# A change to a kernel

A Trainium2 kernel in raw Bass. Each change is traced through the code before it is run; then its result is given, and at the end why.

## The inputs

From the reference program:

~~~python
D_MODEL = 1024
BATCH = 1
SEQ = 256
DEPTH = 2
DEC_BATCH = 8
DEC_SEQ = 1
PAST_LEN = 2048
PAGE_SIZE = 128
D_A = D_MODEL // 2
H_A = 4
DK_A = D_A // H_A
DV_A = D_A // H_A
D_B = D_MODEL // 2
NB_B = 4
BS_B = D_B // NB_B
CONV_W = 4
RG_C = 8.0
H_C = 4
D_C = D_MODEL // 2
DK_C_TOT = D_MODEL // 4
DK_C = DK_C_TOT // H_C
DV_C = D_C // H_C
GATE_RANK = 16
GLA_TAU = 16.0
CHUNK = 64
FFN_DIM = 2816
N_SUB = 3
EPS = 1e-6
IN_SPLITS = (D_A, D_A, D_A, D_A, D_B, D_B, DK_C_TOT, DK_C_TOT, D_C, D_C, GATE_RANK, D_MODEL, D_MODEL, D_MODEL)
N_IN = sum(IN_SPLITS)
kernel_name = 'hybrid_hgrn2_rglru_gla_macaron_adaln_step'
_drawn_inputs = setup_inputs
def setup_inputs(seed: int = 0) -> dict:
    key = jax.random.key(seed)
    ks = iter(jax.random.split(key, 40))
    nrm = lambda shape, s: s * jax.random.normal(next(ks), shape, jnp.float32)
    a0 = jax.random.uniform(next(ks), (DEPTH, D_B), jnp.float32, minval=0.9, maxval=0.999)
    return {
        'x_prompt': nrm((BATCH, SEQ, D_MODEL), 1.0),
        'x_sample': nrm((DEC_BATCH, DEC_SEQ, D_MODEL), 1.0),
        'c_prompt': nrm((BATCH, D_MODEL), 1.0),
        'c_sample': nrm((DEC_BATCH, D_MODEL), 1.0),
        'state_hgrn': nrm((DEPTH, DEC_BATCH, H_A, DK_A, DV_A), 1.0),
        'state_conv': nrm((DEPTH, DEC_BATCH, CONV_W - 1, D_B), 1.0),
        'state_rglru': nrm((DEPTH, DEC_BATCH, D_B), 0.5),
        'state_gla': nrm((DEPTH, DEC_BATCH, H_C, DK_C, DV_C), 1.0),
        'w_ada': nrm((DEPTH, D_MODEL, N_SUB * 3 * D_MODEL), D_MODEL ** -0.5),
        'b_ada': nrm((DEPTH, N_SUB * 3 * D_MODEL), 0.02),
        'norm_gain': 1.0 + nrm((DEPTH, N_SUB, D_MODEL), 0.02),
        'w_ffn_in': nrm((DEPTH, 2, D_MODEL, 2 * FFN_DIM), D_MODEL ** -0.5),
        'w_ffn_out': nrm((DEPTH, 2, FFN_DIM, D_MODEL), FFN_DIM ** -0.5),
        'w_in': nrm((DEPTH, D_MODEL, N_IN), D_MODEL ** -0.5),
        'hgrn_lb_logits': nrm((DEPTH, D_A), 0.1),
        'hgrn_norm': 1.0 + nrm((DEPTH, DV_A), 0.02),
        'conv_w': nrm((DEPTH, CONV_W, D_B), CONV_W ** -0.5),
        'conv_b': nrm((DEPTH, D_B), 0.02),
        'rg_wa': nrm((DEPTH, NB_B, BS_B, BS_B), BS_B ** -0.5),
        'rg_ba': nrm((DEPTH, D_B), 0.02),
        'rg_wx': nrm((DEPTH, NB_B, BS_B, BS_B), BS_B ** -0.5),
        'rg_bx': nrm((DEPTH, D_B), 0.02),
        'rg_lambda': jnp.log(a0) - jnp.log1p(-a0),
        'gla_w_alpha': nrm((DEPTH, GATE_RANK, DK_C_TOT), GATE_RANK ** -0.5),
        'gla_b_alpha': nrm((DEPTH, DK_C_TOT), 0.02),
        'gla_norm': 1.0 + nrm((DEPTH, DV_C), 0.02),
        'w_br_a': nrm((DEPTH, D_A, D_MODEL), D_A ** -0.5),
        'w_br_b': nrm((DEPTH, D_B, D_MODEL), D_B ** -0.5),
        'w_br_c': nrm((DEPTH, D_C, D_MODEL), D_C ** -0.5),
        'w_out': nrm((DEPTH, D_MODEL, D_MODEL), D_MODEL ** -0.5),
        'final_norm': 1.0 + nrm((D_MODEL,), 0.02),
    }
def setup_inputs(seed=0):
    import zlib
    import numpy as np
    out = dict(_drawn_inputs(seed))
    spreads = {}
    factors = {'hgrn_norm': 4.955,
     'conv_b': 2.745,
     'rg_ba': 8.0,
     'rg_bx': 7.784,
     'gla_b_alpha': 4.283,
     'gla_norm': 5.151,
     'final_norm': 2.765}
    for name, (base, spread) in spreads.items():
        noise = np.random.default_rng([zlib.crc32(name.encode()), seed]).standard_normal(out[name].shape)
        drawn = base * np.exp(spread * noise) if base else spread * noise
        out[name] = __import__('jax').numpy.asarray(drawn.astype(out[name].dtype))
    for name, factor in factors.items():
        out[name] = (out[name] * factor).astype(out[name].dtype)
    return out
~~~

## The kernel

This version passes the check below. Parts that the changes do not touch are left out, as marked.

~~~python
import concourse.bass as bass
from concourse import mybir
from contextlib import ExitStack
F = mybir.dt.float32
FR = mybir.dt.float32r
I32 = mybir.dt.int32
ACT = mybir.ActivationFunctionType
ALU = mybir.AluOpType
P = 128
D = 1024
KT = D // P
T, NB = 256, 8
NT = T + NB
NL = 2
# ... lines 15 to 21 left out
OUT_K = (8, 8, 6)
# ... lines 23 to 30 left out
ADA_BLOCKS = [(0, 0), (0, 1)]
ADA_FIRST = {}
def plan_ada():
    for l in range(NL):
# ... lines 35 to 41 stand in the diff
            for n, place in enumerate(places[:2 * len(blocks)]):
                ADA_FIRST[(l, stage, place)] = 8 * len(ADA_BLOCKS) + 4 * n
# ... lines 44 to 59 left out
PE_AT = dict(ca=1, alpha=3, A_vT=13, A_sT=14, C_sT=30, C_vT=(32, 34), A_out=48, C_out=56, A_kT=60, A_S=63, C_kT=66,
             C_S=68, tailT=75, kv=(18, 22, 36, 40, 44, 50), so=(20, 24, 38, 42, 46, 52))
# ... lines 62 to 82 left out
MIX = mixer_units()
# ... lines 84 to 90 stand in the diff
        e = "A" if what in BY_ACT else "V"
        if kind in ("in", "out"):
            out.append((e, what, j, u))
        elif kind == "rg":
# ... lines 95 to 100 stand in the diff
EV_IN, EV_OUT, EV_MIX = "AV" * FT, "V" * KT, "".join(g[0] for g in MG)
# ... lines 102 to 105 left out
def ev_count(e, g):
# ... lines 107 to 116 stand in the diff
          conv_b, rg_wa, rg_ba, rg_wx, rg_bx, rg_lambda, gla_w_alpha, gla_b_alpha, gla_norm, w_br_a,
          w_br_b, w_br_c, w_out, final_norm, y_p, y_s, hg_p, hg_s, cv_p, cv_s, rl_p, rl_s, gl_p, gl_s):
    ctx = ExitStack()
    with ctx:
        def sem(name):
            return ctx.enter_context(nc.semaphore(name))
        def sb(name, shape, dt=F, c=ctx):
            return c.enter_context(nc.sbuf_tensor(name, shape, dt))
# ... lines 125 to 130 left out
        tmp = sb("tmp", [P, KT, NT])
        mod = sb("mod", [P, 72, 9])
        Gs = sb("Gs", [P, KT, 9])
        gate = sb("gate", [P, KT, 9])
        par_all = sb("par_all", [P, NL, NPAR])
# ... lines 136 to 144 left out
        sc = {"A": sb("scA", [P, H, 384]), "C": sb("scC", [P, H, 384])}
        VTA = sb("VTA", [P, 2, 512])
        st = sb("st", [P, 2, NB, P])
        kvT = {"A": sb("kvTA", [P, 2, 256]), "C": sb("kvTC", [P, 2, 192])}
        selS = sb("selS", [P, 4])
        qs = sb("qs", [P, 6, 32])
        soT = sb("soT", [P, 512])
# ... lines 152 to 154 left out
        cbuf = sb("cbuf", [P, 4, 32])
# ... lines 156 to 166 left out
        yH = sb("yH", [P, 12, NT], FR, c=c2)
        yL = sb("yL", [P, 12, NT], FR, c=c2)
        B = {"A": sb("bA", [P, 4, NT], c=c2), "C": sb("bC", [P, 2, NT], c=c2)}
        Q = {"A": sb("qA", [P, 4, NT], c=c2), "C": sb("qC", [P, 2, NT], c=c2)}
        K = {"A": sb("kA", [P, 4, NT], c=c2), "C": sb("kC", [P, 2, NT], c=c2)}
        V = {"A": sb("vA", [P, 4, NT], c=c2), "C": sb("vC", [P, 4, NT], c=c2)}
        GT = {"A": sb("gA", [P, 4, NT], c=c2), "C": sb("gC", [P, 4, NT], c=c2)}
        ca = sb("ca", [P, NT], c=c2)
        XB = sb("XB", [P, 8, NT], c=c2)
        X = {"A": sb("xA", [P, 2, 4, NT], c=c2), "C": sb("xC", [P, 2, 2, NT], c=c2)}
        sg = sb("sg", [P, 2, NT], c=c2)
        flat = lambda t_: t_[:, :, :].rearrange("p k t -> p (k t)")
        O = {"A": Q["A"], "C": V["C"]}
        VT = {"A": VTA, "C": flat(V["A"])[:, 0:D].rearrange("p (t n) -> p t n", t=2)}
        KTT = {"A": flat(K["A"])[:, 0:D].rearrange("p (t n) -> p t n", t=2),
               "C": flat(K["C"])[:, 0:512].rearrange("p (t n) -> p t n", t=2)}
# ... lines 183 to 185 left out
        vblk = [X["A"][:, 0].rearrange("p k t -> p (k t)")[:, n * 512:(n + 1) * 512] for n in range(2)]
# ... lines 187 to 189 left out
        BK = [ctx.enter_context(nc.psum_tensor(f"bank{i}", [P, 512], F)) for i in range(8)]
        AUX = BK[4:]
# ... lines 192 to 195 left out
        evac = {"A": sem("evac_act"), "V": sem("evac_dve")}
        PER = {}
        S = {}
        def event(name, per=1):
            S[name], PER[name] = sem(name), per
        for name, per in (
# ... lines 202 to 210 left out
                ("conv", 1), ("conv_hi", 1), ("conv_lo", 1), ("rg_mm", 6), ("rg_arg", 1), ("rg_tanh", 1), ("rg_nt", 1),
                ("rg_sqrt", 1), ("yb", 1), ("yb_hi", 1), ("yb_lo", 1), ("tailT", 1), ("tail_evac", 1), ("xb_free", 1),
# ... lines 213 to 219 stand in the diff
                ("mrg", 8), ("g_tanh", 12), ("m_hi", 8), ("m_lo", 8)):
            event(name, per)
        st_in = [sem(f"st_in{i}") for i in range(2)]
# ... lines 223 to 237 left out
        def wait(eng, name, L, i=0):
            eng.wait_ge(S[name], L * PER[name] + i + 1)
        def bc(ap, shape):
            return ap.broadcast_to(shape)
# ... lines 242 to 292 left out
        def mm3(out, s, col, rh, rl, start, stop):
            a, b = whi[:, s, col:col + P], wlo[:, s, col:col + P]
            nc.tensor.matmul(out, a, rh, start=start, stop=False)
            nc.tensor.matmul(out, a, rl, start=False, stop=False)
            return nc.tensor.matmul(out, b, rh, start=False, stop=stop)
        def st_in_count(i):
            return 16 * (i // 2 + 1 + (1 if i >= 4 else 0))
        def evacuated(eng, L, what, j):
            group_done(eng, L, "mix", GI[(what, j)])
# ... lines 302 to 375 left out
        def _(pe):
# ... lines 377 to 393 left out
            def ada_units(n0, count):
                for n in range(n0, n0 + count):
                    b, kt = n // 8, n % 8
# ... lines 397 to 404 stand in the diff
                        last = mm(ps[32 * j:32 * j + 32, 0:256].rearrange("p (b i) -> p b i", i=32),
                                  cst[:, kt], src[:, j], start=(kt == 0), stop=(kt == KT - 1))
# ... lines 407 to 472 left out
            def level(L, br, li):
                m = LEVELS[li]
                if li:
                    wait(pe, br + "_up", L, li - 1)
                    wait(pe, br + "_sc", L, li - 1)
# ... lines 478 to 481 left out
                else:
                    wait(pe, "C_f", L)
                    evacuated(pe, L, "ck", 1)
                    wait(pe, "C_z", L)
                    wait(pe, "A_sTe", L)
                for tile in range(2):
                    if m == 128 and tile == 1:
                        continue
                    for h in range(H):
# ... lines 491 to 494 left out
                        k_, q_ = K[br][rows_, j, s0:s0 + P], Q[br][rows_, j, t0:t0 + P]
                        n = P if m in (0, 128) else 64
                        if br == "A":
                            bank, col = (tile, h * P) if m == 0 else (0, tile * 256 + h * n)
                        else:
                            bank, col = 2 + h % 2, (h // 2 * 2 + tile) * n if m < 128 else h // 2 * n
# ... lines 501 to 510 left out
            def sample_T(L, br):
# ... lines 512 to 514 left out
                for p_ in range(2):
                    for g in range(4):
                        rows_ = slice(0, P) if br == "A" else slice(64 * (g // 2), 64 * (g // 2) + 64)
                        h = 2 * p_ + g // 2
                        k_ = K[br][rows_, h if br == "A" else p_, NT - 32:NT]
# ... lines 520 to 524 left out
            def outputs(L, br):
                wait(pe, br + "_sc", L, 8)
                if br == "A":
                    wait(pe, "A_vTe", L)
                    wait(pe, "soe", L, 4)
                else:
                    wait(pe, "C_vTe", L, 1)
                base = 0 if br == "A" else 2
                for h in range(H):
                    o = AUX[base + h // 2][:, (h % 2) * T:(h % 2 + 1) * T]
                    v0, v1 = (VT[br][:, t, h * P:(h + 1) * P] for t in range(2))
# ... lines 536 to 538 left out
            def kend_T(L, br):
# ... lines 540 to 545 left out
                last.then_inc(S[br + "_kT"], 1)
            def final_state(L, br):
                wait(pe, br + "_kTe", L)
                dk = P if br == "A" else 64
                base = 0 if br == "A" else 2
                for h in range(H):
                    for t in range(2):
# ... lines 553 to 581 stand in the diff
                    wait(pe, "A_qs", L)
                if i == 4:
                    wait(pe, "C_qs", L)
                for e in range(1 if br == "A" else 2):
# ... lines 586 to 592 stand in the diff
                wait(pe, br + "_sq", L)
# ... lines 594 to 597 left out
            def head_spread(L, br, pair):
# ... lines 599 to 603 left out
                for e in range(2):
                    r_ = 32 * (2 * pair + e)
# ... lines 606 to 608 left out
            def mixer(L):
                g = [0]
                def take_bank():
                    if g[0] == 0:
                        before_stage(pe, L, "mix")
# ... lines 614 to 620 stand in the diff
                    last = tr(AUX[0][:, j * 32 + 24:j * 32 + 32], hrow[:, j * P:(j + 1) * P], ident[0:8, 0:8])
                last.then_inc(S["rowsT"], 1)
                for u, (kind, what, j) in enumerate(MIX):
                    n = unit(L, "mix", u)
# ... lines 625 to 631 stand in the diff
                            last = mm3(ps, s, k * P, hH[:, k], hL[:, k], k == 0, k == KT - 1)
# ... lines 633 to 650 stand in the diff
                            last = mm3(ps, s, k * P, yH[:, k], yL[:, k], k == 0, k == KT - 1)
# ... lines 652 to 671 left out
                    for t in range(2):
                        if u == PE_AT["C_vT"][t]:
                            if t == 0:
                                wait(pe, "C_sTe", L)
                            else:
                                wait(pe, "C_vTe", L, 0)
                            values_T(L, "C", t, 1).then_inc(S["C_vT"], 1)
                    for br in "AC":
                        for li in range(9):
                            if u == PE_LV[br][li]:
# ... lines 682 to 690 stand in the diff
                        if u == HEAD_AT[br]["ms"]:
# ... lines 692 to 844 left out
        def _(act):
            def a(out, in_, func, **k):
                return nc.scalar.activation(out, in_, func, **k)
# ... lines 848 to 866 left out
            def A_(ins):
                ins.then_inc(act_seq, 1)
                seq[0] += 1
            def own(L):
                act.wait_ge(act_seq, seq[0])
# ... lines 872 to 922 left out
                    apply_norm(l, sub)
# ... lines 924 to 930 stand in the diff
                    "mc": (ACT.Tanh, lambda j: gate_c[j]),
                }
                for u, (kind, what, j) in enumerate(MIX):
                    n_unit = unit(L, "mix", u)
                    split_hi(act, n_unit + LOOK)
                    for n, (e, w, t, ug) in enumerate(MG):
# ... lines 937 to 944 left out
                        if w == "bx" and t == 0:
                            wait(act, "ca_mm", L)
# ... lines 947 to 950 left out
                        if w == "mc" and t < 2:
                            evacuated(act, L, "brb", 6 + t)
# ... lines 953 to 959 stand in the diff
                        if w == "bx":
                            a(tmp[:, t], BK[n % 3][:, 0:NT], ACT.Identity, scale=par_all[:, L, PC["convw"] + 12 + t:PC["convw"] + 13 + t],
                              bias=par_all[:, L, PC["convb"] + t:PC["convb"] + t + 1])
                        a(dst(t), BK[n % 3][:, 0:NT], fn, **kw).then_inc(evac["A"], 1)
                    if what in ("q", "cg", "ag"):
# ... lines 965 to 967 left out
# ... lines 968 to 973 stand in the diff
# ... lines 974 to 976 left out
                        a(x1, x1, ACT.Ln, bias=1.0).then_inc(S["A_ln"], 1)
                    if u == 6:
# ... lines 979 to 982 left out
                        a(c1_, c1_, ACT.Ln, bias=1.0).then_inc(S["C_ln"], 1)
# ... lines 984 to 1000 left out
                    if u == PE_AT["A_sT"] + 1:
                        wait(act, "A_sT", L)
                        a(kvT["A"][:, :, :].rearrange("p j n -> p (j n)"), AUX[2][:, :], ACT.Copy).then_inc(S["A_sTe"], 1)
                    if u == PE_AT["C_sT"] + 1:
                        wait(act, "C_sT", L)
                        a(kvT["C"][:, :, :].rearrange("p j n -> p (j n)"), AUX[1][:, 0:384], ACT.Copy).then_inc(S["C_sTe"], 1)
                    for t in range(2):
# ... lines 1008 to 1021 stand in the diff
                    for br in "AC":
                        base = 0 if br == "A" else 2
                        if u == PE_AT[br + "_out"] + 1:
                            wait(act, br + "_o", L)
                            for t in range(2):
                                last = a(O[br][:, 2 * t:2 * t + 2, 0:T],
                                         AUX[base + t][:, :].rearrange("p (h t) -> p h t", h=2), ACT.Copy,
                                         scale=O_SCALE[br])
# ... lines 1030 to 1089 left out
        def _(dve):
# ... lines 1091 to 1097 left out
            def st_(ins):
                ins.then_inc(dve_set, 1)
                n0[0] += 1
                dve.wait_ge(dve_set, n0[0])
# ... lines 1102 to 1135 left out
            st_(v.tensor_copy(both("low"), s8(0)))
            st_(ts(both("nsp"), both("lam"), -1.0, 0.0, ALU.mult, ALU.max))
# ... lines 1138 to 1143 stand in the diff
            mi = lambda k: mask[:, k, :].bitcast(I32)
# ... lines 1145 to 1149 left out
            def V_(ins):
                ins.then_inc(dve_seq, 1)
                seq[0] += 1
            def own(L):
                dve.wait_ge(dve_seq, seq[0])
# ... lines 1155 to 1239 left out
            def mixer(L):
                z, x0, x1, kk = B["A"], X["A"][:, 0], X["A"][:, 1], K["A"]
# ... lines 1242 to 1257 stand in the diff
                    off = T - 2 * T // m
                    return B[br][:, :, 0:T] if m == 1 else DEC[br][:, :, off:off + T // m]
                def update(br, li):
                    n_h = 4 if br == "A" else 2
                    q_, k_ = Q[br][:, :, 0:T], K[br][:, :, 0:T]
                    wait(dve, br + "_mm", L, li - 1)
# ... lines 1264 to 1287 left out
                            last = v.tensor_copy(sc["A"][:, :, P:2 * P], AUX[0][:, :].rearrange("p (h t) -> p h t", h=4))
                        else:
                            for e in range(2):
                                last = v.tensor_copy(sc["C"][:, :, P:2 * P].rearrange("p (j e) t -> p j e t", e=2)[:, :, e],
                                                     AUX[2 + e][:, 0:256].rearrange("p (j t) -> p j t", j=2))
# ... lines 1293 to 1318 left out
                    last.then_inc(S[br + "_sc"], 1)
# ... lines 1320 to 1327 stand in the diff
                        if w == "o":
                            own(L)
                            add_tile(L, ps, t)
                        elif w in ("bra", "brb", "brc"):
                            if w == "brb":
                                evacuated(dve, L, "mb", t)
                                v.scalar_tensor_tensor(tmp[:, t], sg[:, t % 2], 1.0, ps, ALU.add, ALU.mult)\
                                    .then_inc(evac["V"], 1)
                            else:
                                s_ = XB[:, t] if w == "bra" else gate_c[t]
                                evacuated(dve, L, "ma" if w == "bra" else "mc", t)
                                own(L)
                                v.scalar_tensor_tensor(rstd[:, 0], s_, 1.0, ps, ALU.add, ALU.mult)\
                                    .then_inc(evac["V"], 1)
# ... lines 1342 to 1348 left out
                        elif w in ("q", "cg", "ag"):
# ... lines 1350 to 1367 stand in the diff
                        neg_abs(x1, z[:, :, :]).then_inc(S["A_abs"], 1)
# ... lines 1369 to 1380 left out
                    if u == 6:
# ... lines 1382 to 1385 left out
                        tt(kk[:, :, :], x0, z[:, :, :], ALU.subtract).then_inc(S["A_ls"], 1)
                    if u == 7:
                        wait(dve, "C_ln", L)
                        tt(c0_, c0_, c1_, ALU.subtract).then_inc(S["C_ls"], 1)
                    if u == 8:
                        wait(dve, "A_exp", L)
                        for h in range(H):
                            v.tensor_scalar(kk[:, h], kk[:, h], pcol("oml", h), None, ALU.mult)
# ... lines 1394 to 1403 stand in the diff
                    if u == 14:
                        wait(dve, "conv_hi", L)
                        tt(yL[:, 8:12], cv, yH[:, 8:12].bitcast(F), ALU.subtract).then_inc(S["conv_lo"], 1)
                    if u == 16:
                        evacuated(dve, L, "q", 3)
                        dve.wait_ge(set_zero, 1)
                        v.tensor_copy(qs[:, 0:4, 0:NB], Q["A"][:, :, T:NT]).then_inc(S["A_qs"], 1)
                    if u == 26:
                        evacuated(dve, L, "cq", 1)
                        v.tensor_copy(qs[:, 4:6, 0:NB], Q["C"][:, :, T:NT]).then_inc(S["C_qs"], 1)
                    for br in "AC":
                        for li in range(9):
# ... lines 1416 to 1441 stand in the diff
                                                    ALU.mult, ALU.add))
# ... lines 1443 to 1486 stand in the diff
                        r_ = X["A"][:, 1, 0]
# ... lines 1488 to 1493 left out
                        if u == at["inverse"]:
                            wait(dve, br + "_root", L)
                            v.reciprocal(r_, r_).then_inc(S[br + "_rec"], 1)
# ... lines 1497 to 1562 left out
~~~

## The check

Each version is built for the chip and then run in the instruction-level simulator with its race detector on. The run must end, and the outputs must be finite and agree with the reference within bounds. A version can fail by a data race, a semaphore race, a deadlock, NaN or inf, wrong values, a read of memory that it has not written, or a refusal by the build. The simulator fills memory that was never written with NaN and refuses most reads of bytes that still belong to an earlier tile. The race detector takes semaphore waits and drains, with what follows from them, as order. Queue order serves between TensorE's matmuls and transposes, except in the row-tile case below; on another engine it does not order a compute instruction's write after an earlier compute instruction's read, whatever the distance. It also counts as data races, when nothing orders them, two engines on one PSUM bank and 32-partition quadrant, reads included; two matmuls from different row tiles of one tiling mode into one bank and quadrant; and two Pool instructions in which different Q7 cores both read or both write the same 16 partitions, the cores being counted from each operand's start partition. A wait on an engine's compute instruction covers its earlier compute instructions. Most reads of SBUF or PSUM bytes last written under another tensor's name are refused, padding included.

## Change 1, to the kernel above

~~~diff
--- before.py
+++ after.py
@@ -35,7 +35,7 @@
         for stage, places, blocks in (
                 ("in0", (7, 17, 27, 37), [(l, 2), (l, 3)]),
                 ("out0", (7, 15), [(l, 4)]),
-                ("mix", (3, 7, 11, 15, 56, 64), [(l, 5), (l, 6), (l, 7)]),
+                ("mix", (4, 14, 26, 38, 52, 64), [(l, 5), (l, 6), (l, 7)]),
                 ("in1", (7, 17, 27, 37), [(l, 8), (l + 1, 0)]),
                 ("out1", (7, 15), [(l + 1, 1)])):
             blocks = [b for b in blocks if b[0] < NL]
@@ -84,7 +84,7 @@
 assert len(MIX) == U_MIX
 COLS = dict(f=C_AF, q=C_AQ, i=C_AI, cq=C_CQ, ck=C_CK, cv=C_CV, bx=C_BX, bg=C_BG, cg=C_CG, ag=C_AG,
             ma=C_MA, mb=C_MB, mc=C_MC)
-BY_ACT = {"f", "bx", "bg", "wa", "wx", "ma", "mb", "mc"}
+BY_ACT = {"f", "bx", "bg", "wa", "wx", "ma", "mb", "mc", "i", "cq", "ck", "cv"}
 def mixer_groups():
     out = []
     for u, (kind, what, j) in enumerate(MIX):
@@ -95,6 +95,8 @@
             out += [(e, what, n, u) for n in range(4)]
         elif kind == "br":
             out += [(e, "br" + what, 2 * j + n, u) for n in range(2)]
+        out += [("V", "so", i, u) for i in (4, 5) if PE_AT["so"][i] == u]
+        out += [("V", "kv", i, u) for i in range(6) if PE_AT["kv"][i] == u]
     return out
 MG = mixer_groups()
 GI = {(what, j): n for n, (_, what, j, _) in enumerate(MG)}
@@ -107,10 +109,11 @@
     return EV[:g].count(e)
 SCRATCH = 4096
 PC = dict(gain=0, convw=24, convb=40, rba=44, rbx=48, lam=52, glab=56, hnorm=58, gnorm=59, lb=60,
-          fnorm=68, bada=76, low=148, oml=152, nsp=156)
-NPAR = 160
+          fnorm=68, bada=76, low=148, oml=152, nsp=156, nsp2=160)
+NPAR = 164
 LEVELS = [0, 1, 2, 4, 8, 16, 32, 64, 128]
-PE_LV = {"A": (17, 20, 24, 27, 31, 34, 38, 41, 45), "C": (26, 31, 34, 37, 40, 43, 47, 50, 54)}
+PE_LV = {"A": (17, 20, 24, 27, 30, 33, 37, 41, 45), "C": (26, 31, 34, 37, 40, 43, 47, 50, 54)}
+RG_AT = dict(tanh=18, gate=22, exp=22, square=24, scaled=26, root=25, u=27, scan=28, y=30, high=31, low=31)
 BATCHES = [("A", 0), ("A", 1), ("A", 2), ("A", 3), ("C", 0), ("C", 1)]
 def trunk(nc, x_prompt, x_sample, c_prompt, c_sample, state_hgrn, state_conv, state_rglru, state_gla,
           w_ada, b_ada, norm_gain, w_ffn_in, w_ffn_out, w_in, hgrn_lb_logits, hgrn_norm, conv_w,
@@ -213,7 +216,7 @@
                 ("A_o", 1), ("A_oe", 1), ("C_o", 1), ("C_oe", 1),
                 ("A_kT", 1), ("A_kTe", 1), ("C_kT", 1), ("C_kTe", 1),
                 ("A_S", 1), ("A_Se", 1), ("C_S", 1), ("C_Se", 1),
-                ("vblk", 4), ("kv", 6), ("st_new", 6), ("so", 6), ("so_T", 6), ("soe", 6),
+                ("vblk", 4), ("kv", 6), ("st_f", 6), ("st_new", 6), ("so", 6), ("so_T", 6), ("soe", 6),
                 ("A_sq", 1), ("A_w", 1), ("A_ms", 1), ("A_root", 1), ("A_rec", 1), ("A_spread", 2), ("A_y", 2), ("A_hi", 1),
                 ("A_lo", 1), ("C_sq", 1), ("C_w", 1), ("C_ms", 1), ("C_root", 1), ("C_rec", 1), ("C_spread", 2), ("C_y", 2),
                 ("C_hi", 1), ("C_lo", 1),
@@ -397,8 +400,6 @@
                     ps = ada_bank(b)
                     if kt == 0 and ADA_BEFORE[b] is not None:
                         wait(pe, "ada_turned", 0, ADA_BEFORE[b])
-                    if kt == 0 and ADA_BLOCKS[b][1] == 7:
-                        wait(pe, "soe", ADA_BLOCKS[b][0], 5)
                     has_landed(pe, "a", n)
                     src = raw[:, raw_of("a", n), :].rearrange("p (b j i) -> p j b i", j=4, i=32)
                     for j in range(4):
@@ -553,29 +554,27 @@
                         last = mm(AUX[base][0:dk, h * P:(h + 1) * P], KTT[br][:, t, h * dk:(h + 1) * dk],
                                   VT[br][:, t, h * P:(h + 1) * P], start=(t == 0), stop=(t == 1))
                 last.then_inc(S[br + "_S"], 1)
-            def sample_kv(L, i):
+            def sample_kv(L, i, bank):
                 br, j = BATCHES[i]
                 wait(pe, "vblk", L, i // 2 if br == "A" else j + 2)
                 if i == 0:
                     wait(pe, "A_sc", L, 0)
-                    wait(pe, "ada_turned", 0, ADA_BLOCKS.index((L, 6)))
                 else:
                     wait(pe, "soe", L, i - 1)
+                if i == 2:
+                    wait(pe, "C_vTe", L, 1)
                 if i == 5:
                     wait(pe, "A_oe", L)
-                if i == 2:
-                    wait(pe, "C_vTe", L, 1)
-                halves = (AUX[1], BK[3])
                 for g in range(2 * (j % 2), 2 * (j % 2) + 2) if br == "A" else range(4):
                     r_ = slice(32 * g, 32 * g + 32)
+                    o_ = slice(0, P) if br == "A" else slice(64 * (g // 2), 64 * (g // 2) + 64)
                     if br == "A":
-                        out, k_, vb = halves[g % 2][:, :], kvT["A"][r_, j // 2, 0:P], vblk[i // 2]
+                        k_, vb = kvT["A"][r_, j // 2, 0:P], vblk[i // 2]
                     else:
-                        out = halves[g % 2][64 * (g // 2):64 * (g // 2) + 64, :]
                         k_, vb = kvT["C"][r_, j, 0:64], vblk[j]
-                    last = mm(out, k_, vb[r_, :], start=True, stop=True)
+                    last = mm((AUX[1], bank)[g % 2][o_, :], k_, vb[r_, :], start=True, stop=True)
                 last.then_inc(S["kv"], 1)
-            def sample_o(L, i):
+            def sample_o(L, i, bank):
                 br, j = BATCHES[i]
                 wait(pe, "st_new", L, i)
                 if i == 0:
@@ -586,7 +585,7 @@
                     rows_ = slice(0, P) if br == "A" else slice(64 * e, 64 * e + 64)
                     q_ = qs[rows_, j if br == "A" else 4 + j]
                     for n in range(4):
-                        last = mm((AUX[1], BK[3])[e][32 * n:32 * n + 32, 0:256].rearrange("p (b v) -> p b v", b=NB), q_,
+                        last = mm((AUX[1], bank)[e][32 * n:32 * n + 32, 0:256].rearrange("p (b v) -> p b v", b=NB), q_,
                                   st[rows_, i % 2, :, 32 * n:32 * n + 32], start=True, stop=True)
                 last.then_inc(S["so"], 1)
             def head_ms(L, br):
@@ -614,7 +613,7 @@
                     if g[0] >= 3:
                         group_done(pe, L, "mix", g[0] - 3)
                     g[0] += 1
-                    return BK[(g[0] - 1) % 3][:, 0:NT]
+                    return BK[(g[0] - 1) % 3]
                 pe.wait_ge(rows_in, (L + 1) * 32)
                 for j in range(4):
                     tr(AUX[0][:, j * 32:j * 32 + 24], crow[:, j * P:(j + 1) * P], ident[0:24, 0:24])
@@ -625,7 +624,7 @@
                     s = n % SLOTS
                     unit_ready(pe, n)
                     if kind == "in":
-                        ps = take_bank()
+                        ps = take_bank()[:, 0:NT]
                         for k in range(KT):
                             if u == 0 and k % 2 == 0:
                                 wait(pe, "h_lo", L, 4 + k // 2)
@@ -633,18 +632,18 @@
                     elif kind == "rg":
                         wait(pe, "conv_lo", L)
                         for n in range(4):
-                            last = mm3(take_bank(), s, n * P, yH[:, 8 + n], yL[:, 8 + n], True, True)
+                            last = mm3(take_bank()[:, 0:NT], s, n * P, yH[:, 8 + n], yL[:, 8 + n], True, True)
                             if n < 3:
                                 last.then_inc(S["rg_mm"], 1)
                     elif kind == "br":
                         y0 = {"a": 0, "b": 4, "c": 8}[what]
                         wait(pe, {"a": "A_lo", "b": "yb_lo", "c": "C_lo"}[what], L)
                         for n in range(2):
-                            ps = take_bank()
+                            ps = take_bank()[:, 0:NT]
                             for k in range(4):
                                 last = mm3(ps, s, k * 256 + n * P, yH[:, y0 + k], yL[:, y0 + k], k == 0, k == 3)
                     else:
-                        ps = take_bank()
+                        ps = take_bank()[:, 0:NT]
                         for k in range(KT):
                             if j == 0:
                                 wait(pe, "m_lo", L, k)
@@ -682,9 +681,9 @@
                                 level(L, br, li)
                     for i in range(6):
                         if u == PE_AT["so"][i]:
-                            sample_o(L, i)
+                            sample_o(L, i, take_bank() if i >= 4 else None)
                         if u == PE_AT["kv"][i]:
-                            sample_kv(L, i)
+                            sample_kv(L, i, take_bank())
                     for br in "AC":
                         if u == PE_AT[br + "_out"]:
                             outputs(L, br)
@@ -924,7 +923,9 @@
             def mixer(L):
                 z, x0, x1, kk = B["A"], X["A"][:, 0], X["A"][:, 1], K["A"]
                 EVAC = {
-                    "f": (ACT.Copy, lambda j: B["A"][:, j]),
+                    "f": (ACT.Copy, lambda j: B["A"][:, j]), "i": (ACT.Copy, lambda j: V["A"][:, j]),
+                    "cq": (ACT.Copy, lambda j: Q["C"][:, j]), "ck": (ACT.Copy, lambda j: K["C"][:, j]),
+                    "cv": (ACT.Copy, lambda j: V["C"][:, j]),
                     "bx": (ACT.Copy, lambda j: XB[:, j]), "bg": (ACT.Gelu_apprx_tanh, lambda j: XB[:, 4 + j]),
                     "wa": (ACT.Tanh, lambda j: tmp[:, 4 + j]), "wx": (ACT.Tanh, lambda j: XB[:, j]),
                     "ma": (ACT.Tanh, lambda j: XB[:, j]), "mb": (ACT.Tanh, lambda j: sg[:, j % 2]),
@@ -953,7 +954,7 @@
                         if w == "mc" and t >= 4:
                             evacuated(act, L, "bra", t - 4)
                         fn, dst = EVAC[w]
-                        kw = dict(scale=0.5) if fn == ACT.Tanh else {}
+                        kw = dict(scale=0.5) if fn == ACT.Tanh else dict(scale=64.0 ** -0.5) if w == "cq" else {}
                         if w in ("wa", "wx"):
                             c = PC["rba" if w == "wa" else "rbx"] + t
                             kw["bias"] = par_all[:, L, c:c + 1]
@@ -968,6 +969,23 @@
                         dst = Q["A"] if what == "q" else GT[what[0].upper()]
                         a(dst[:, j], BK[GI[(what, j)] % 3][:, 0:NT], ACT.Tanh, scale=0.5)\
                             .then_inc(S["g_tanh"], 1)
+                    if u == PE_AT["ca"] + 1:
+                        wait(act, "ca_mm", L)
+                        a(ca[:, :], AUX[3][:, 0:NT], ACT.Copy).then_inc(S["ca_done"], 1)
+                    for br, w_ in (("A", 512), ("C", 256)):
+                        if u == PE_AT[br + "_kT"] + 1:
+                            wait(act, br + "_kT", L)
+                            for t in range(2):
+                                last = a(KTT[br][:, t], AUX[(0 if br == "A" else 2) + t][:, 0:w_], ACT.Copy)
+                            last.then_inc(S[br + "_kTe"], 1)
+                    for i in range(6):
+                        br, j_ = BATCHES[i]
+                        if u == PE_AT["kv"][i]:
+                            act.wait_ge(st_in[i % 2], L * 64 + st_in_count(i))
+                            wait(act, br + "_f", L)
+                            for b in range(NB):
+                                last = a(st[:, i % 2, b], st[:, i % 2, b], ACT.Copy, scale=B[br][:, j_, T + b:T + b + 1])
+                            last.then_inc(S["st_f"], 1)
                     if u == 3:
                         nc.scalar.preload_act_table_set("natural_log_exp_and_others")
                     if u == 5:
@@ -1008,14 +1026,22 @@
                         if u == PE_AT["C_vT"][t] + 1:
                             wait(act, "C_vT", L, t)
                             a(VT["C"][:, t], AUX[1][:, :], ACT.Copy).then_inc(S["C_vTe"], 1)
-                    if u == 23:
-                        wait(act, "rg_arg", L)
-                        a(GT["A"][:, :], tmp[:, 4:8], ACT.Tanh)
-                        a(tmp[:, 4:8], tmp[:, 4:8], ACT.Exp, scale=2.0).then_inc(S["rg_tanh"], 1)
-                    if u == 25:
+                    if u == RG_AT["tanh"]:
+                        evacuated(act, L, "wa", 3)
+                        for jj in range(4):
+                            c, c2_ = PC["nsp"] + jj, PC["nsp2"] + jj
+                            A_(a(GT["A"][:, jj], tmp[:, 4 + jj], ACT.Tanh, scale=par_all[:, L, c:c + 1], bias=par_all[:, L, c:c + 1]))
+                    if u == RG_AT["exp"]:
+                        own(L)
+                        for jj in range(4):
+                            c, c2_ = PC["nsp"] + jj, PC["nsp2"] + jj
+                            last = a(tmp[:, 4 + jj], tmp[:, 4 + jj], ACT.Exp, scale=par_all[:, L, c2_:c2_ + 1],
+                                     bias=par_all[:, L, c2_:c2_ + 1])
+                        last.then_inc(S["rg_tanh"], 1)
+                    if u == RG_AT["root"]:
                         wait(act, "rg_nt", L)
                         a(GT["A"][:, :], GT["A"][:, :], ACT.Sqrt).then_inc(S["rg_sqrt"], 1)
-                    if u == 29:
+                    if u == RG_AT["high"]:
                         wait(act, "yb", L)
                         a(yH[:, 4:8], XB[:, 4:8], ACT.Copy).then_inc(S["yb_hi"], 1)
                     O_SCALE = {"A": 0.5, "C": 1.0}
@@ -1138,6 +1164,7 @@
             dve.wait_ge(set_act, 3)
             st_(tt(both("nsp"), both("nsp"), s8(4), ALU.add))
             st_(v.tensor_single_scalar(both("nsp"), both("nsp"), -2.0, ALU.mult))
+            st_(v.tensor_single_scalar(both("nsp2"), both("nsp"), 2.0, ALU.mult))
             for n in range(4):
                 st_(v.tensor_copy(selS[32 * n:32 * n + 32, :],
                                   ident[32 * n:32 * n + 32, 32 * n + 24 + 4 * (n % 2):32 * n + 28 + 4 * (n % 2)]))
@@ -1242,16 +1269,20 @@
                 zc, c0_, c1_ = B["C"], X["C"][:, 0], X["C"][:, 1]
                 cv, r4, bx, bg, t4 = tmp[:, 0:4], tmp[:, 4:8], XB[:, 0:4], XB[:, 4:8], GT["A"]
                 pcol = lambda n, j=0: par_all[:, L, PC[n] + j:PC[n] + j + 1]
-                def conv_tiles(lo_, hi_):
+                def conv_tile(j):
+                    evacuated(dve, L, "bx", j)
                     for d in range(1, 4):
                         own(L)
-                        for j in range(lo_, hi_):
-                            w = pcol("convw", (3 - d) * 4 + j)
-                            V_(v.scalar_tensor_tensor(cv[:, j, d:T], bx[:, j, 0:T - d], w, cv[:, j, d:T],
-                                                      ALU.mult, ALU.add))
-                            buf = cbuf[:, j, 0:24].rearrange("p (b i) -> p b i", i=3)[:, :, 3 - d]
-                            V_(v.scalar_tensor_tensor(cv[:, j, T:NT], buf, w, cv[:, j, T:NT],
-                                                      ALU.mult, ALU.add))
+                        V_(v.scalar_tensor_tensor(cv[:, j, d:T], bx[:, j, 0:T - d], pcol("convw", (3 - d) * 4 + j), cv[:, j, d:T],
+                                                  ALU.mult, ALU.add))
+                def conv_samples():
+                    taps = soT[:, 0:96].rearrange("p (j b i) -> p j b i", j=4, i=3)
+                    w = par_all[:, L, PC["convw"]:PC["convw"] + 12].rearrange("p (i j o) -> p j o i", j=4, o=1)
+                    V_(tt(taps, cbuf[:, :, 0:24].rearrange("p j (b i) -> p j b i", i=3), bc(w, [P, 4, NB, 3]), ALU.mult))
+                    own(L)
+                    for i in range(3):
+                        V_(tt(cv[:, :, T:NT], cv[:, :, T:NT], taps[:, :, :, i], ALU.add))
+                        own(L)
                 def halves(t_, m):
                     return t_.rearrange("p h (n two m) -> p h n two m", two=2, m=m)
                 def decay(br, m):
@@ -1320,8 +1351,35 @@
                 for u, (kind, what, j) in enumerate(MIX):
                     n_unit = unit(L, "mix", u)
                     split_lo(dve, n_unit + LOOK)
+                    for i in range(6):
+                        br, j_ = BATCHES[i]
+                        if u == PE_AT["kv"][i] + 1:
+                            wait(dve, "kv", L, i)
+                            wait(dve, "st_f", L, i)
+                            ps = BK[GI[("kv", i)] % 3]
+                            late, early = (st[:, i % 2, b:b + 4].rearrange("p b v -> p (b v)") for b in (4, 0))
+                            tt(late, late, ps[:, :], ALU.add).then_inc(evac["V"], 1)
+                            tt(early, early, AUX[1][:, :], ALU.add).then_inc(S["st_new"], 1)
+                        if u == PE_AT["so"][i] + 1:
+                            wait(dve, "so", L, i)
+                            if i:
+                                wait(dve, "soe", L, i - 1)
+                            last = v.transpose(soT[:, 0:256], AUX[1][:, 0:256])
+                            if br == "C":
+                                last.then_inc(S["so_T"], 1)
+                                ps = BK[GI[("so", i)] % 3]
+                                v.transpose(soT[:, 256:512], ps[:, 0:256]).then_inc(evac["V"], 1)
+                                evacuated(dve, L, "so", i)
+                            else:
+                                last.then_inc(S["so_T"], 1)
+                            wait(dve, "so_T", L, i)
+                            for e in range(1 if br == "A" else 2):
+                                dst = O["A"][:, j_, T:NT] if br == "A" else O["C"][:, 2 * j_ + e, T:NT]
+                                last = v.tensor_single_scalar(dst, soT[:, 256 * e:256 * e + 33 * (NB - 1) + 1:33],
+                                                              0.5 if br == "A" else 1.0, ALU.mult)
+                            last.then_inc(S["soe"], 1)
                     for n, (e, w, t, ug) in enumerate(MG):
-                        if ug != u or e != "V":
+                        if ug != u or e != "V" or w in ("kv", "so"):
                             continue
                         unit_used(dve, n_unit)
                         ps = BK[n % 3][:, 0:NT]
@@ -1350,18 +1408,10 @@
                             g_ = (Q["A"] if w == "q" else GT[w[0].upper()])[:, t]
                             wait(dve, "g_tanh", L, t + {"q": 0, "cg": 4, "ag": 8}[w])
                             v.scalar_tensor_tensor(g_, g_, 1.0, ps, ALU.add, ALU.mult).then_inc(evac["V"], 1)
-                        elif w == "cq":
-                            v.tensor_single_scalar(Q["C"][:, t], ps, 64.0 ** -0.5, ALU.mult).then_inc(evac["V"], 1)
-                        else:
-                            dst = {"i": V["A"], "ck": K["C"], "cv": V["C"]}[w]
-                            v.tensor_copy(dst[:, t], ps).then_inc(evac["V"], 1)
                     if u == 0:
                         wait(dve, "rowsT", L)
                         v.tensor_copy(cbuf[:, :, :], AUX[0][:, 0:128].rearrange("p (j c) -> p j c", j=4))\
                             .then_inc(S["rows_evac"], 1)
-                    if u == PE_AT["ca"] + 1:
-                        wait(dve, "ca_mm", L)
-                        v.tensor_copy(ca[:, :], AUX[3][:, 0:NT]).then_inc(S["ca_done"], 1)
                     if u == 4:
                         evacuated(dve, L, "f", 3)
                         V_(v.tensor_single_scalar(x0, z[:, :, :], 0.0, ALU.min))
@@ -1394,10 +1444,9 @@
                             last = ts(z[:, h], x0[:, h], pcol("oml", h), pcol("low", h), ALU.mult, ALU.add)
                         last.then_inc(S["A_f"], 1)
                     if 9 <= u < 13:
-                        evacuated(dve, L, "bx", u - 9)
-                        conv_tiles(u - 9, u - 8)
+                        conv_tile(u - 9)
                     if u == 12:
-                        own(L)
+                        conv_samples()
                         V_(v.tensor_copy(tail[:, :, 0:11], bx[:, :, T - 3:NT]))
                         own(L)
                         dve.sem_inc(S["conv"], 1)
@@ -1416,26 +1465,24 @@
                             if u == PE_LV[br][li] + 1:
                                 keep(br, li)
                                 update(br, li + 1)
-                    if u == 22:
+                    if u == RG_AT["gate"]:
                         evacuated(dve, L, "wx", 3)
                         V_(v.scalar_tensor_tensor(bx, bx, 1.0, cv, ALU.add, ALU.mult))
-                        for jj in range(4):
-                            last = ts(r4[:, jj], r4[:, jj], 1.0, pcol("nsp", jj), ALU.add, ALU.mult)
-                        last.then_inc(S["rg_arg"], 1)
-                    if u == 24:
+                    if u == RG_AT["square"]:
                         wait(dve, "rg_tanh", L)
                         own(L)
                         V_(v.scalar_tensor_tensor(cv, r4, 1.0, t4[:, :, :], ALU.add, ALU.mult))
                         own(L)
                         ts(t4[:, :, :], t4[:, :, :], -0.25, 1e-34, ALU.mult, ALU.max).then_inc(S["rg_nt"], 1)
+                    if u == RG_AT["scaled"]:
                         V_(v.scalar_tensor_tensor(bx, r4, 1.0, bx, ALU.add, ALU.mult))
                         own(L)
                         V_(v.tensor_single_scalar(r4, cv, 1.0, ALU.add))
-                    if u == 26:
+                    if u == RG_AT["u"]:
                         own(L)
                         wait(dve, "rg_sqrt", L)
                         tt(bx, t4[:, :, :], bx, ALU.mult).then_inc(S["rg_u"], 1)
-                    if u == 27:
+                    if u == RG_AT["scan"]:
                         wait(dve, "rg_u", L)
                         for jj in range(4):
                             V_(v.tensor_tensor_scan(cv[:, jj, 0:T], r4[:, jj, 0:T], bx[:, jj, 0:T], 0.0,
@@ -1443,44 +1490,15 @@
                         V_(tt(cv[:, :, T:NT], r4[:, :, T:NT], cbuf[:, :, 24:32], ALU.mult))
                         own(L)
                         V_(tt(cv[:, :, T:NT], cv[:, :, T:NT], bx[:, :, T:NT], ALU.add))
-                    if u == 28:
+                    if u == RG_AT["y"]:
                         own(L)
                         V_(v.tensor_copy(tail[:, :, 11:20], cv[:, :, T - 1:NT]))
                         evacuated(dve, L, "bg", 3)
                         tt(bg, bg, cv, ALU.mult).then_inc(S["yb"], 1)
-                    if u == 29:
+                    if u == RG_AT["low"]:
                         wait(dve, "yb_hi", L)
                         tt(yL[:, 4:8], bg, yH[:, 4:8].bitcast(F), ALU.subtract).then_inc(S["yb_lo"], 1)
                         own(L)
-                    for br, w_ in (("A", 512), ("C", 256)):
-                        if u == PE_AT[br + "_kT"] + 1:
-                            wait(dve, br + "_kT", L)
-                            for t in range(2):
-                                last = v.tensor_copy(KTT[br][:, t], AUX[(0 if br == "A" else 2) + t][:, 0:w_])
-                            last.then_inc(S[br + "_kTe"], 1)
-                    for i in range(6):
-                        br, j_ = BATCHES[i]
-                        if u == PE_AT["kv"][i] + 1:
-                            wait(dve, "kv", L, i)
-                            dve.wait_ge(st_in[i % 2], L * 64 + st_in_count(i))
-                            for b in range(NB):
-                                last = v.scalar_tensor_tensor(st[:, i % 2, b], st[:, i % 2, b], B[br][:, j_, T + b:T + b + 1],
-                                                              (AUX[1], BK[3])[b // 4][:, (b % 4) * P:(b % 4 + 1) * P],
-                                                              ALU.mult, ALU.add)
-                            last.then_inc(S["st_new"], 1)
-                        if u == PE_AT["so"][i] + 1:
-                            wait(dve, "so", L, i)
-                            if i:
-                                wait(dve, "soe", L, i - 1)
-                            for e in range(1 if br == "A" else 2):
-                                last = v.transpose(soT[:, 256 * e:256 * e + 256], (AUX[1], BK[3])[e][:, 0:256])
-                            last.then_inc(S["so_T"], 1)
-                            wait(dve, "so_T", L, i)
-                            for e in range(1 if br == "A" else 2):
-                                dst = O["A"][:, j_, T:NT] if br == "A" else O["C"][:, 2 * j_ + e, T:NT]
-                                last = v.tensor_single_scalar(dst, soT[:, 256 * e:256 * e + 33 * (NB - 1) + 1:33],
-                                                              0.5 if br == "A" else 1.0, ALU.mult)
-                            last.then_inc(S["soe"], 1)
                     for br, y0 in (("A", 0), ("C", 8)):
                         at = HEAD_AT[br]
                         base = 0 if br == "A" else 2
~~~

### Trace

1. The hunks, in order.
- `plan_ada` mix places become (4, 14, 26, 38, 52, 64).
- `BY_ACT` gains i, cq, ck, cv. `mixer_groups` gains "kv" for six batches and "so" for batches 4 and 5.
- `NPAR` becomes 164 with `nsp2`. `PE_LV["A"]` entries 4 and 5 become 30 and 33. `RG_AT` is new.
- Event `st_f` is new. The ada wait on `soe` 5 is dropped.
- `sample_kv` and `sample_o` replace BK[3] by a ring bank. The kv wait on `ada_turned` is dropped. `take_bank` returns a whole bank.
- ACT takes four evacuations, `ca`, `KTT`, and the scaling of `st` by f. Tanh and Exp of the RG gate use per-partition scale and bias.
- DVE: `conv_tile`, `conv_samples` (scratch soT), kv/so work at the head of a trip, and RG steps at new units.

2. Do the ring indices agree? PE takes the unit's own banks, then so, then kv; `MG` appends in that order. kv is at 18, 22, 36, 40, 44, 50 and so at 20, 24, 38, 42, 46, 52, so no unit holds both. PE's g therefore equals the MG index, and `BK[GI[("kv", i)] % 3]` names the bank PE filled.

3. Do V increments keep MG order? A kv at unit 18 follows unit 18's groups and precedes unit 19's. DVE serves it at the head of trip 19, before that trip's groups, and the loop skips w in ("kv","so"). `late` increments `evac["V"]` once. For C batches the second transpose increments it once, and A batches of so have no group. Each count is met once, in order.

4. Can the ring lock? At unit 18 PE takes the unit's bank, then kv's. Three groups after kv the bank is needed again. DVE trip 19 waits for `kv` 0 and `st_f` 0, both produced in trip 18, before needing anything of unit 19. Even four RG groups in one unit would not close a cycle. Middle: kv 2 at 36 waits `soe` 1 (DVE 25) and `C_vTe` 1 (ACT 35). Last: kv 5 at 50 waits `soe` 4 (DVE 47) and `A_oe` (ACT 49); A's `outputs` at 48 waits `soe` 4. All point backwards.

5. kv halves: `(AUX[1], bank)[g % 2]`. Even g carries samples 0–3 and odd g samples 4–7. DVE adds `ps` to `late` (4:8) and AUX[1] to `early` (0:4), each 512 wide. For C, g = 0 and 2 write AUX[1] from different row tiles but into partitions 0:64 and 64:128, so different quadrants; g = 1 and 3 likewise in the ring bank. The Trainium skill's PSUM page puts the collision on bank and quadrant, so these stay apart.

6. `st`: ACT waits for `st_in`, scales in place by f, and signals `st_f`; DVE adds after `st_f`; `st_new` sits on the second add and so covers the first. PE waits `st_new`. The st_in targets for slot 0 are 16, 32 and 64, plus 64 per layer, as before; only the waiter moved. f[:, T+b] is behind `br + "_f"`. A [P,1] scale on ACTIVATE is a form the ScalarE page gives. The load lines are left out.

7. Removed waits on `ada_turned` and `soe` 5: both kept BK[3] apart between ada and the sample work. No printed line of sample work uses BK[3] now. `ada_bank` is left out; nothing printed puts its mix blocks in AUX[1] or the ring.

8. sample_o for i < 4 gets bank None, and e is only 0 there, so None is never sliced. For i = 4 and 5 the second half is read from the ring bank, then `evacuated(dve, L, "so", i)` and `so_T` precede the diagonal read of soT. `soe` i-1 guards the overwrite.

9. soT as scratch at u = 12: taps is written then `own(L)`, and each add is followed by `own(L)`. The first transpose at DVE trip 21 comes after those. In layer 1, `own` in the earlier `conv_tile` waits on a later dve_seq value, covering layer 0's soT reads. Weight check: tap i uses convw + 4i + j, equal to the old (3-d)*4+j with buffer 3-d. The views are [P,4,8,3] against [P,4,1,3] broadcast. Every tap is added to cv T:NT, which ACT has filled; conv_tile(3) waited for bx 3.

10. Does conv lose an order? Each d has `own`, and each j starts with `evacuated(dve, L, "bx", j)`. `conv` is raised after `own`, so the overwrite of XB by wx still has its event.

11. RG arithmetic: formerly (r+1)*nsp, then tanh and exp(2·). Now tanh(nsp·r+nsp) and exp(nsp2·r+nsp2) with nsp2 = 2·nsp: the same function. `both("nsp2")` follows nsp through `st_`. In-place Exp at 22 waits `own`, which covers the four Tanh reads. DVE at 24 waits `rg_tanh`. Its `cv` overwrite is behind `own` after the 22 read. At 26, bx reads r4, then `own`, then r4 is overwritten. 27 waits `rg_sqrt` (ACT 25), 28 waits `rg_u`, 30 starts with `own`, and 31 pairs `yb_hi` with ACT 31.

12. Does ACT deadlock on itself at 18, `evacuated(act, L, "wa", 3)`? That needs wa's unit at or before 18. `mixer_units` is left out. The block follows the trip's evacuations, so 18 itself would do. Likewise GT["A"] is rewritten by the ag tanh after 27; that wait is left out too. `rg_u` is the available event.

13. Moved evacuations: V["A"], Q["C"], K["C"] and V["C"] are now ACT's. PE level C waits `evacuated(pe, L, "ck", 1)`, which follows MG's engine; DVE waits cq 1 at 26, and reads K["C"] after `C_mm`. O["C"] samples are written by DVE behind kv and so, hence behind PE's reads. The cq scale is kept: 64.0 ** -0.5.

14. KTT on ACT overwrites K. PE's `A_kT` precedes it, and A's last update sits at DVE 46, well before PE 60; kend_T's waits are left out. PE's final_state waits `_kTe`. ca is copied at ACT 2, with PE's alpha at 3, and `ca_done` keeps its count of 1.

15. PE_LV: A's levels 30 and 33 use AUX[0] only; C_sT at 30 uses AUX[1]. DVE serves 31 and 34, and the next A levels, 33 and 37, come later. No cycle arises.

16. Weighing: no printed line yields a fault. The riskiest new access is DVE's add from the ring bank into `st`, closed by `wait(dve, "st_f", L, i)` and `wait(dve, "kv", L, i)`. What remains open are unseen unit positions behind RG_AT and the ada bank map. The forecast is that it should pass, with a hang or data race as the remaining chance.

Verdict before the run: it passes the check (chance of passing: 74 in 100).

### Result

The version passed the check.

## Why change 1 passed

A near version deadlocked:

~~~text
DeadlockException: Deadlock detected!
simulate(): machine quiescent with 30 timeline(s) still parked — deadlock:
  Core 0: PE waits for DVE, DVE waits for PE.
  Core 0: PE is stuck at I-4949 (Matmult, kernel.py:587): C_sc (Sem147) is 7 and must be >= 8. DVE I-17892 (CopyPredicated, kernel.py:1363) would add 1, but comes 7 instructions after I-17883, where DVE is stuck; 10 more instructions would add to it.
  Core 0: DVE is stuck at I-17883 (EventSemaphore, just before kernel.py:1382): unit_done (Sem108) is 123 and must be >= 124. PE I-4982 (Matmult, kernel.py:301) would add 1, but comes 30 instructions after I-4949, where PE is stuck; 316 more instructions would add to it.
[cut]
~~~

From that version to this one (the hunks that bear on the fault; 6 others are left out):

~~~diff
--- before.py
+++ after.py
@@ -96,4 +96,6 @@
         elif kind == "br":
             out += [(e, "br" + what, 2 * j + n, u) for n in range(2)]
+        out += [("V", "so", i, u) for i in (4, 5) if PE_AT["so"][i] == u]
+        out += [("V", "kv", i, u) for i in range(6) if PE_AT["kv"][i] == u]
     return out
 MG = mixer_groups()
@@ -113,7 +115,4 @@
 PE_LV = {"A": (17, 20, 24, 27, 30, 33, 37, 41, 45), "C": (26, 31, 34, 37, 40, 43, 47, 50, 54)}
 RG_AT = dict(tanh=18, gate=22, exp=22, square=24, scaled=26, root=25, u=27, scan=28, y=30, high=31, low=31)
-def latest(places, u, same):
-    found = [i for i, p_ in enumerate(places) if p_ < u or (same and p_ == u)]
-    return found[-1] if found else None
 BATCHES = [("A", 0), ("A", 1), ("A", 2), ("A", 3), ("C", 0), ("C", 1)]
 def trunk(nc, x_prompt, x_sample, c_prompt, c_sample, state_hgrn, state_conv, state_rglru, state_gla,
@@ -563,5 +555,5 @@
                                   VT[br][:, t, h * P:(h + 1) * P], start=(t == 0), stop=(t == 1))
                 last.then_inc(S[br + "_S"], 1)
-            def sample_kv(L, i):
+            def sample_kv(L, i, bank):
                 br, j = BATCHES[i]
                 wait(pe, "vblk", L, i // 2 if br == "A" else j + 2)
@@ -574,7 +566,4 @@
                 if i == 5:
                     wait(pe, "A_oe", L)
-                li = latest(PE_LV["C"], PE_AT["kv"][i], True)
-                if li is not None:
-                    wait(pe, "C_sc", L, li)
                 for g in range(2 * (j % 2), 2 * (j % 2) + 2) if br == "A" else range(4):
                     r_ = slice(32 * g, 32 * g + 32)
@@ -584,11 +573,7 @@
                     else:
                         k_, vb = kvT["C"][r_, j, 0:64], vblk[j]
-                    if g % 2 == 0:
-                        last = mm(AUX[1][o_, :], k_, vb[r_, :], start=True, stop=True)
-                    else:
-                        mm(AUX[2][o_, 256:512], k_, vb[r_, 0:256], start=True, stop=True)
-                        last = mm(AUX[3][o_, 256:512], k_, vb[r_, 256:512], start=True, stop=True)
+                    last = mm((AUX[1], bank)[g % 2][o_, :], k_, vb[r_, :], start=True, stop=True)
                 last.then_inc(S["kv"], 1)
-            def sample_o(L, i):
+            def sample_o(L, i, bank):
                 br, j = BATCHES[i]
                 wait(pe, "st_new", L, i)
@@ -631,5 +614,5 @@
                         group_done(pe, L, "mix", g[0] - 3)
                     g[0] += 1
-                    return BK[(g[0] - 1) % 3][:, 0:NT]
+                    return BK[(g[0] - 1) % 3]
                 pe.wait_ge(rows_in, (L + 1) * 32)
                 for j in range(4):
@@ -699,7 +682,7 @@
                     for i in range(6):
                         if u == PE_AT["so"][i]:
-                            sample_o(L, i)
+                            sample_o(L, i, take_bank() if i >= 4 else None)
                         if u == PE_AT["kv"][i]:
-                            sample_kv(L, i)
+                            sample_kv(L, i, take_bank())
                     for br in "AC":
                         if u == PE_AT[br + "_out"]:
@@ -1369,6 +1352,33 @@
                     n_unit = unit(L, "mix", u)
                     split_lo(dve, n_unit + LOOK)
+                    for i in range(6):
+                        br, j_ = BATCHES[i]
+                        if u == PE_AT["kv"][i] + 1:
+                            wait(dve, "kv", L, i)
+                            wait(dve, "st_f", L, i)
+                            ps = BK[GI[("kv", i)] % 3]
+                            late, early = (st[:, i % 2, b:b + 4].rearrange("p b v -> p (b v)") for b in (4, 0))
+                            tt(late, late, ps[:, :], ALU.add).then_inc(evac["V"], 1)
+                            tt(early, early, AUX[1][:, :], ALU.add).then_inc(S["st_new"], 1)
+                        if u == PE_AT["so"][i] + 1:
+                            wait(dve, "so", L, i)
+                            if i:
+                                wait(dve, "soe", L, i - 1)
+                            last = v.transpose(soT[:, 0:256], AUX[1][:, 0:256])
+                            if br == "C":
+                                last.then_inc(S["so_T"], 1)
+                                ps = BK[GI[("so", i)] % 3]
+                                v.transpose(soT[:, 256:512], ps[:, 0:256]).then_inc(evac["V"], 1)
+                                evacuated(dve, L, "so", i)
+                            else:
+                                last.then_inc(S["so_T"], 1)
+                            wait(dve, "so_T", L, i)
+                            for e in range(1 if br == "A" else 2):
+                                dst = O["A"][:, j_, T:NT] if br == "A" else O["C"][:, 2 * j_ + e, T:NT]
+                                last = v.tensor_single_scalar(dst, soT[:, 256 * e:256 * e + 33 * (NB - 1) + 1:33],
+                                                              0.5 if br == "A" else 1.0, ALU.mult)
+                            last.then_inc(S["soe"], 1)
                     for n, (e, w, t, ug) in enumerate(MG):
-                        if ug != u or e != "V":
+                        if ug != u or e != "V" or w in ("kv", "so"):
                             continue
                         unit_used(dve, n_unit)
@@ -1490,26 +1500,4 @@
                         tt(yL[:, 4:8], bg, yH[:, 4:8].bitcast(F), ALU.subtract).then_inc(S["yb_lo"], 1)
                         own(L)
-                    for i in range(6):
-                        br, j_ = BATCHES[i]
-                        if u == PE_AT["kv"][i] + 1:
-                            wait(dve, "kv", L, i)
-                            wait(dve, "st_f", L, i)
-                            for b0, b1, src in ((0, 4, AUX[1][:, :]), (4, 6, AUX[2][:, 256:512]), (6, 8, AUX[3][:, 256:512])):
-                                s_ = st[:, i % 2, b0:b1].rearrange("p b v -> p (b v)")
-                                last = tt(s_, s_, src, ALU.add)
-                            last.then_inc(S["st_new"], 1)
-                        if u == PE_AT["so"][i] + 1:
-                            wait(dve, "so", L, i)
-                            if i:
-                                wait(dve, "soe", L, i - 1)
-                            for e in range(1 if br == "A" else 2):
-                                last = v.transpose(soT[:, 256 * e:256 * e + 256], AUX[1 + e][:, 256 * e:256 * e + 256])
-                            last.then_inc(S["so_T"], 1)
-                            wait(dve, "so_T", L, i)
-                            for e in range(1 if br == "A" else 2):
-                                dst = O["A"][:, j_, T:NT] if br == "A" else O["C"][:, 2 * j_ + e, T:NT]
-                                last = v.tensor_single_scalar(dst, soT[:, 256 * e:256 * e + 33 * (NB - 1) + 1:33],
-                                                              0.5 if br == "A" else 1.0, ALU.mult)
-                            last.then_inc(S["soe"], 1)
                     for br, y0 in (("A", 0), ("C", 8)):
                         at = HEAD_AT[br]
~~~

The easiest place to break was PSUM room for the kv halves. The near version put the odd half in `AUX[2]` and `AUX[3]`, beside branch C's levels, and so added `wait(pe, "C_sc", L, li)`.

For kv 5 at unit 50, `latest(PE_LV["C"], PE_AT["kv"][i], True)` gives level 7, also at unit 50. That matches the message: PE is stuck at I-4949, with `C_sc` at 7 where 8 is needed. The eighth increment comes from DVE's `keep`, which runs at `PE_LV[br][li] + 1`, trip 51, after that trip's group loop. DVE is stuck at I-17883 on `unit_done`, just before a group evacuation (likely a "brb" group of unit 51). The PE instruction that would raise it, I-4982, comes after I-4949. The message prints both edges; the trip number is inferred.

In the passing version the odd half goes to `(AUX[1], bank)[g % 2]`, with `bank` from `take_bank()`, so for that bank PE waits only for the group three back, `group_done(pe, L, "mix", g[0] - 3)`. DVE drains it with `tt(late, late, ps[:, :], ALU.add).then_inc(evac["V"], 1)` at the head of the next trip, before that trip's groups, which is also the order `mixer_groups` counts. The rule is from the code: a PE wait must not need a DVE step queued behind later PE work.

On a chip. No chip run of this version is shown, and a pass in the simulator leaves that open.

The trace in hindsight. The forecast was right. Step 4 decided it, with steps 2 and 3: the ring order and the head-of-trip drain leave no PE wait that needs later PE work, the cycle that the near version had.

Step 1 is incomplete: "entries 4 and 5 become 30 and 33" omits entry 6, which goes from 38 to 37; three entries change. Step 15 does use 37.

Steps 7, 10, 12, 13 and 14 leaned partly on left-out lines: the ada bank map, the consumer of `conv`, the unit of wa, the waits before the ag tanh, the readers of the C tiles, and the waits of `kend_T`. For the simulator the pass settles these: no race or hang came of them. The trace named no fault.

To carry over. When PE work borrows a PSUM bank and waits for DVE to free it, check where DVE's freeing step stands in its own trip: if it follows a group that needs PE's next unit, the wait closes a cycle.
